# A change to a kernel

A Trainium2 kernel in raw Bass. Each change is traced through the code before it is run; then its result is given, and at the end why.

## The inputs

From the reference program:

~~~python
D_MODEL = 1024
BATCH = 1
SEQ = 1024
DEPTH = 2
DEC_BATCH = 8
DEC_SEQ = 8
PAST_LEN = 2048
PAGE_SIZE = 128
F32 = jnp.float32
N_EVEN = (DEPTH + 1) // 2
N_ODD = DEPTH // 2
GLA_HEADS = 4
GLA_DK = 64
GLA_DV = 128
GLA_GATE_RANK = 16
GLA_TAU = 16.0
GLA_CHUNK = 16
DSA_HEADS = 8
DSA_KV_HEADS = 2
DSA_GROUP = DSA_HEADS // DSA_KV_HEADS
HEAD_DIM = 64
IDX_HEADS = 8
IDX_DIM = 64
DSA_TOPK = 256
DSA_QBLOCK = 128
SWA_HEADS = 16
SWA_KV_HEADS = 4
SWA_GROUP = SWA_HEADS // SWA_KV_HEADS
WINDOW = 128
ROPE_THETA = 150000.0
D_FF = -(-8 * D_MODEL // (3 * 256)) * 256
ALPHA = (2.0 * DEPTH) ** 0.25
BETA = (8.0 * DEPTH) ** -0.25
LN_EPS = 1e-5
RMS_EPS = 1e-6
EVEN_COLS = (GLA_HEADS * GLA_DK, GLA_HEADS * GLA_DK, GLA_HEADS * GLA_DV, GLA_HEADS * GLA_DV, GLA_GATE_RANK,
             DSA_HEADS * HEAD_DIM, DSA_KV_HEADS * HEAD_DIM, DSA_KV_HEADS * HEAD_DIM,
             IDX_HEADS * IDX_DIM, IDX_DIM, IDX_HEADS)
EVEN_MIX = GLA_HEADS * GLA_DV + DSA_HEADS * HEAD_DIM
def setup_inputs(seed: int = 0) -> dict:
    key = jax.random.key(seed)
    ks = iter(jax.random.split(key, 32))
    nrm = lambda shape, scale: jax.random.normal(next(ks), shape, F32) * scale
    n_pages = PAST_LEN // PAGE_SIZE
    n_used = DEC_BATCH * n_pages
    n_pool = n_used + (n_used + 3) // 4
    perm = jax.random.permutation(next(ks), n_pool)
    page_table = perm[:n_used].reshape(DEC_BATCH, n_pages).astype(jnp.int32)
    return {
        "x_prompt": nrm((BATCH, SEQ, D_MODEL), 1.0),
        "x_sample": nrm((DEC_BATCH, DEC_SEQ, D_MODEL), 1.0),
        "cache_k": nrm((N_EVEN, n_pool, PAGE_SIZE, DSA_KV_HEADS, HEAD_DIM), 1.0),
        "cache_v": nrm((N_EVEN, n_pool, PAGE_SIZE, DSA_KV_HEADS, HEAD_DIM), 1.0),
        "cache_idx": nrm((N_EVEN, n_pool, PAGE_SIZE, IDX_DIM), 1.0),
        "state_gla": nrm((N_EVEN, DEC_BATCH, GLA_HEADS, GLA_DK, GLA_DV), 1.0),
        "state_swa_k": nrm((N_ODD, DEC_BATCH, WINDOW, SWA_KV_HEADS, HEAD_DIM), 1.0),
        "state_swa_v": nrm((N_ODD, DEC_BATCH, WINDOW, SWA_KV_HEADS, HEAD_DIM), 1.0),
        "page_table": page_table,
        "w_in_even": nrm((N_EVEN, D_MODEL, sum(EVEN_COLS)), D_MODEL ** -0.5),
        "gla_gate_w2": nrm((N_EVEN, GLA_GATE_RANK, GLA_HEADS * GLA_DK), GLA_GATE_RANK ** -0.5),
        "gla_gate_b": nrm((N_EVEN, GLA_HEADS * GLA_DK), 0.1),
        "gla_norm_g": 1.0 + nrm((N_EVEN, GLA_DV), 0.02),
        "w_out_even": nrm((N_EVEN, EVEN_MIX, D_MODEL), EVEN_MIX ** -0.5 * BETA),
        "w_in_odd": nrm((N_ODD, D_MODEL, sum(ODD_COLS)), D_MODEL ** -0.5),
        "swa_sinks": nrm((N_ODD, SWA_HEADS), 1.0),
        "w_out_odd": nrm((N_ODD, ODD_MIX, D_MODEL), ODD_MIX ** -0.5 * BETA),
        "ffn_w_gu": nrm((DEPTH, D_MODEL, 2 * D_FF), D_MODEL ** -0.5),
        "ffn_w_down": nrm((DEPTH, D_FF, D_MODEL), D_FF ** -0.5 * BETA),
        "ln_g": 1.0 + nrm((DEPTH, 2, D_MODEL), 0.02),
        "ln_b": nrm((DEPTH, 2, D_MODEL), 0.02),
    }
def setup_inputs(seed=0):
    import zlib
    import numpy as np
    out = dict(_drawn_inputs(seed))
    spreads = {}
    factors = {'gla_norm_g': 31.054,
     'swa_sinks': 8.0,
     'cache_k': 4.07,
     'cache_v': 3.288,
     'cache_idx': 3.466}
    for name, (base, spread) in spreads.items():
        noise = np.random.default_rng([zlib.crc32(name.encode()), seed]).standard_normal(out[name].shape)
        drawn = base * np.exp(spread * noise) if base else spread * noise
        out[name] = __import__('jax').numpy.asarray(drawn.astype(out[name].dtype))
    for name, factor in factors.items():
        out[name] = (out[name] * factor).astype(out[name].dtype)
    return out
~~~

## The kernel

This version passes the check below. Parts that the changes do not touch are left out, as marked.

~~~python
from contextlib import ExitStack
import math
import concourse.bass as bass
from concourse import mybir
ALU = mybir.AluOpType
ACT = mybir.ActivationFunctionType
AX_X = mybir.AxisListType.X
F32 = mybir.dt.float32
F32R = mybir.dt.float32r
BF16 = mybir.dt.bfloat16
I32 = mybir.dt.int32
U8 = mybir.dt.uint8
P = 128
# ... lines 14 to 87 left out
    link(nc.vector.tensor_scalar(below, x, thr, None, ALU.is_lt, ALU.add, accum_out=num))
# ... lines 89 to 91 left out
def even_in(nc, st, A, C, O, x_tile, H, Hs):
# ... lines 93 to 122 left out
    with ExitStack() as ctx:
# ... lines 124 to 131 left out
        ps = ctx.enter_context(nc.psum_tensor("ine_ps", [P, 8, 512], F32))
# ... lines 133 to 233 left out
        with ExitStack() as early, nc.Block() as block:
# ... lines 235 to 426 left out
            def _(dve):
# ... lines 428 to 486 left out
                link(nc.vector.tensor_tensor_scan(count, ones[:, 0:1].to_broadcast([P, LH]), equal, 0.0, ALU.mult, ALU.add))
# ... lines 488 to 493 left out
        gsb = lambda n, s, d=F32: ctx.enter_context(nc.sbuf_tensor(f"gla_{n}", s, d))
        gsem = lambda n: st.sem(f"gla_{n}")
        S = gsb("S", [P, 2, DV])
# ... lines 497 to 532 left out
        half = lambda h: slice(64 * (h % 2), 64 * (h % 2) + 64)
# ... lines 534 to 547 left out
        with nc.Block() as block:
# ... lines 549 to 590 left out
            def _(pe):
# ... lines 592 to 595 left out
                def gate_inputs(i):
                    r = rows(i)
                    nc.tensor.transpose(misc[0:16, 256:256 + r], tile_of(i)[0:r, C_GG:C_GG + 16], st.ident[0:r, 0:r]).then_inc(gg_done, 1)
# ... lines 599 to 620 left out
                def qk_transposes(i):
# ... lines 622 to 624 left out
                    for p in range(2):
                        nc.tensor.transpose(misc[:, p * P:p * P + r], T[0:r, C_GQ + p * P:C_GQ + (p + 1) * P], st.ident[0:r, 0:r])
                        last = nc.tensor.transpose(misc[:, (2 + p) * P:(2 + p) * P + r], T[0:r, C_GK + p * P:C_GK + (p + 1) * P],
                                                   st.ident[0:r, 0:r])
                    last.then_inc(t_done, 1)
                def level(i, l):
# ... lines 631 to 641 left out
                    for h in range(GLA_H):
                        kk = kT[half(h), s, h // 2, 0:r] if l == 0 else EE[half(h), s, l, h // 2, 0:r]
                        qq = qT[half(h), s, h // 2, 0:r] if l == 0 else EE[half(h), s, l, h // 2, 0:r]
                        last = nc.tensor.matmul(pair[0:r, h % 2, (h // 2) * P:(h // 2) * P + r], kk, qq, start=True, stop=True)
                    last.then_inc(lev_done, 1)
                def kin_transposes(i):
# ... lines 648 to 651 left out
                    for p in range(2):
                        last = nc.tensor.transpose(misc[0:r, p * P:(p + 1) * P], kin[:, p, 0:r], st.ident[:, :])
                    last.then_inc(kt_done, 1)
                def outputs(i):
# ... lines 656 to 660 left out
                    for h in range(GLA_H):
# ... lines 662 to 664 left out
                        if i < NT:
                            last = nc.tensor.matmul(o, qin[half(h), i % 2, h // 2, 0:r], S[half(h), h // 2, :],
                                                    start=False, stop=True)
                        else:
                            last = nc.tensor.matmul(o, oT[:, h % 2, h // 2, :], st.ident[:, :], start=False, stop=True)
                    last.then_inc(o_done, 1)
                def state_products(i, bank, kin_of):
                    T = tile_of(i)
                    for h in range(GLA_H):
                        last = nc.tensor.matmul(bank[half(h), (h // 2) * DV:(h // 2 + 1) * DV], kin_of(h // 2)[:, half(h)],
# ... lines 675 to 711 left out
                for h in range(GLA_H):
                    for b in range(DEC_BATCH):
                        last = nc.tensor.matmul(ps[:, 4 * (h % 2), (h // 2) * NS + 8 * b:(h // 2) * NS + 8 * b + 8],
                                                SS[half(h), b, h // 2, :], qin[half(h), NT % 2, h // 2, 8 * b:8 * b + 8],
# ... lines 716 to 836 left out
            def _(pool):
                projection = low_parts(pool, nc.gpsimd.tensor_tensor, CW, NCH, RING)
                def gate(i):
# ... lines 840 to 842 left out
                    nc.gpsimd.tensor_tensor(g4, g4, ng[0:r, :].unsqueeze(1).to_broadcast([r, 4, DV]), ALU.mult).then_inc(gate_done, 1)
# ... lines 844 to 873 left out
            def _(dve):
# ... lines 875 to 902 left out
                def take_level(i, l):
# ... lines 904 to 907 left out
                    for hf in range(2):
                        ins = nc.vector.copy_predicated(
                            A_sb[0:r, hf, :, 0:r], lev[0:r, l:l + 1, 0:r].to_broadcast([r, 2, r]),
                            pair[0:r, hf, 0:2 * P].rearrange("s (h t) -> s h t", h=2)[:, :, 0:r])
                    ins.then_inc(lev_used, 1)
                def decay_state(i, state, b, bank):
                    for p in range(2):
                        ins = nc.vector.scalar_tensor_tensor(
                            out=state[:, p, :], in0=state[:, p, :], scalar=final_decay(i, p, b),
                            in1=bank[:, p * DV:(p + 1) * DV], op0=ALU.mult, op1=ALU.add)
# ... lines 918 to 971 left out
def dsa_out(nc, st, A, C, O, YTs, hT, bias_ahead, KI, KT, IKT, heads_T, lent, causal):
# ... lines 973 to 1030 left out
    with ExitStack() as ctx:
        sb = lambda n, s, d=F32: ctx.enter_context(nc.sbuf_tensor(f"dsa_{n}", s, d))
# ... lines 1033 to 1046 left out
        Pb, PT = sb("P", [P, 2, SEQ]), sb("PT", [P, 2, NT, P])
# ... lines 1048 to 1051 left out
        ps = ctx.enter_context(nc.psum_tensor("dsa_ps", [P, 8, 512], F32))
# ... lines 1053 to 1065 left out
        half = lambda kv: slice(64 * kv, 64 * kv + 64)
# ... lines 1067 to 1072 left out
        def bank(name):
# ... lines 1074 to 1076 left out
        with nc.Block() as block:
# ... lines 1078 to 1115 left out
            def _(pe):
# ... lines 1117 to 1120 left out
                def query_transposes(name):
# ... lines 1122 to 1129 left out
                    for g in range(4):
                        last = nc.tensor.transpose(bank(name)[:, g * P:(g + 1) * P], T[:, g * P:(g + 1) * P], st.ident[:, :])
# ... lines 1132 to 1147 left out
                def dots(u):
                    _, t, h, c = u
                    n = min(512, (t + 1) * P - 512 * c)
                    nc.tensor.matmul(ps[:, dot_bank[u], 0:n], iqT[half(h % 2), h // 2, :],
                                     IKT[half(h % 2), 512 * c:512 * c + n], start=True, stop=True).then_inc(dot_done, 1)
                def scores(n):
# ... lines 1154 to 1167 left out
                    for c, (c0, w) in enumerate(cut):
                        for kv in range(2):
                            last = nc.tensor.matmul(ps[:, 2 * kv + c, 0:w], qTs[i % 2][half(kv), m, :],
                                                    KT[half(kv), c0:c0 + w], start=False, stop=True)
                            if c == len(cut) - 1:
                                last.then_inc(s_done, 1)
                def transpose_probs(i, n):
                    a = i * NH + n
                    pe.wait_ge(e_done, a + 1)
                    for c in range(ptg(i)):
                        slot_free(("p", i, n, c))
                        for j in range(4 * c, min(4 * c + 4, BLOCK[i] + 1)):
                            last = nc.tensor.transpose(bank(("p", i, n, c))[:, (j % 4) * P:(j % 4 + 1) * P],
                                                       Pb[:, a % 2, j * P:(j + 1) * P], st.ident[:, :])
# ... lines 1182 to 1193 left out
                def x_transposes(j):
                    r = rows(out_tile[j])
                    pe.wait_ge(norm_done, j + 1)
                    for hf in range(2):
                        slot_free(("x", j, hf))
                        for k in range(4):
                            kk = 4 * hf + k
                            last = nc.tensor.transpose(bank(("x", j, hf))[:, k * P:k * P + r],
                                                       X[0:r, j % RING_X, kk * P:(kk + 1) * P], st.ident[0:r, 0:r])
                        last.then_inc(t_done, 1)
                def y_transposes(i):
                    T = tile(i)
                    pe.wait_ge(y_done, i + 1)
                    for hf in range(2):
                        slot_free(("y", i, hf))
                        for k in range(4):
# ... lines 1210 to 1215 stand in the diff
                    if n >= 1:
                        values(*((i, 2 * m - 1) if m >= 1 else (i - 1, NH - 1)))
# ... lines 1218 to 1237 left out
                    values(i, 2 * m)
                    if m == 0 and i >= 1:
# ... lines 1240 to 1251 stand in the diff
                def query_copy(name):
                    kind, s = name
                    act.wait_ge(t_done, number[name] + 1)
                    to = iqT if kind == "iq" else qTs[s % 2]
                    nc.scalar.mul(to, bank(name).rearrange("p (a t) -> p a t", a=4), 1.0 if kind == "iq" else AS).then_inc(t_read, 1)
# ... lines 1257 to 1279 left out
                def copy_probs(i, n):
# ... lines 1281 to 1283 left out
                    for c in range(ptg(i)):
                        w = min(4, BLOCK[i] + 1 - 4 * c)
                        act.wait_ge(t_done, number[("p", i, n, c)] + 1)
                        nc.scalar.copy(PT[:, a % 2, 4 * c:4 * c + w, :],
                                       bank(("p", i, n, c))[:, 0:w * P].rearrange("p (a t) -> p a t", t=P)).then_inc(t_read, 1)
                def copy_x(j):
                    t = out_tile[j]
                    for hf in range(2):
                        act.wait_ge(t_done, number[("x", j, hf)] + 1)
                        nc.scalar.copy(hT[:, 4 * hf:4 * hf + 4, t * P:t * P + rows(t)],
                                       bank(("x", j, hf)).rearrange("p (k t) -> p k t", k=4)[:, :, 0:rows(t)]).then_inc(t_read, 1)
                def copy_y(i):
                    for hf in range(2):
# ... lines 1297 to 1299 left out
                        nc.scalar.copy(YT[:, i % 2, 4 * hf:4 * hf + 4, :],
                                       bank(("y", i, hf)).rearrange("p (a t) -> p a t", a=4)).then_inc(t_read, 1)
# ... lines 1302 to 1378 left out
            def _(dve):
                link = chained(dve, dch)
                link(nc.vector.tensor_scalar(identb[:, :], st.ident[:, :], NEG, None, ALU.mult))
# ... lines 1382 to 1431 left out
                def scaled_outputs(i):
# ... lines 1433 to 1436 left out
                    for kv in range(2):
                        ins = nc.vector.tensor_tensor(
                            T[:, T_DQ + kv * 256:T_DQ + (kv + 1) * 256].rearrange("p (g d) -> p g d", g=4),
                            ps[:, 6, kv * 256:(kv + 1) * 256].rearrange("p (g d) -> p g d", g=4),
                            rs[:, kv::2].unsqueeze(2).to_broadcast([P, 4, HD]), ALU.mult)
# ... lines 1442 to 1471 left out
def dsa_sample(nc, st, A, C, O, Hs, XT, bias_ahead, KI, prompt_KT, IKT, heads_T, lent, causal):
# ... lines 1473 to 1481 left out
    with ExitStack() as ctx:
        sb = lambda n, s, d=F32: ctx.enter_context(nc.sbuf_tensor(f"smp_{n}", s, d))
# ... lines 1484 to 1496 left out
        Pb, PT = sb("P", [P, LK]), sb("PT", [P, PAGES + 1, P])
# ... lines 1498 to 1503 left out
        ps = ctx.enter_context(nc.psum_tensor("smp_ps", [P, 8, 512], F32))
# ... lines 1505 to 1535 left out
        with nc.Block() as block:
# ... lines 1537 to 1573 left out
            def _(pe):
                I64 = st.ident[0:NS, 0:NS]
# ... lines 1576 to 1581 left out
                for f in range(2):
                    for t in range(4):
                        last = nc.tensor.transpose(ps[:, 3 + f, t * P:(t + 1) * P], KI[:, 4 * f + t, 0:P], st.ident[:, :])
                    last.then_inc(ix_done, 1)
                for a in range(AHEAD):
                    for g in range(4):
                        last = nc.tensor.transpose(ps[:, 5 + a, g * P:(g + 1) * P], IQ[:, a, g * P:(g + 1) * P], st.ident[:, :])
# ... lines 1589 to 1609 left out
                def keys_T(p):
                    for b in (2 * p, 2 * p + 1):
                        pe.wait_ge(k_in[b % 4], 16 * PAGES * (b // 4 + 1))
                        for q in range(4):
# ... lines 1614 to 1616 left out
                            for j in range(4):
                                last = nc.tensor.transpose(ps[:, 5 + g % 2, j * P:(j + 1) * P], Kp[b % 4][:, 4 * q + j, :],
                                                           st.ident[:, :])
# ... lines 1620 to 1624 left out
                for p in range(NP_):
# ... lines 1626 to 1645 left out
                    for c in range(5):
# ... lines 1647 to 1649 left out
                        for j in range(4 * c, min(4 * c + 4, PAGES + 1)):
                            n = P if j < PAGES else DEC_SEQ
                            last = nc.tensor.transpose(ps[0:n, 5 + g % 2, (j % 4) * P:(j % 4 + 1) * P],
                                                       Pb[:, j * P:j * P + n], st.ident[:, :])
                        last.then_inc(pt_done, 1)
                    if p == NP_ - 1:
                        pe.wait_ge(more_in, 32)
                        for a in range(2):
                            for g in range(4):
                                last = nc.tensor.transpose(ps[:, 2 + a, g * P:(g + 1) * P], IQ[:, a, g * P:(g + 1) * P], st.ident[:, :])
# ... lines 1660 to 1691 left out
                for f in range(2):
                    pe.wait_ge(pt_copied, 5 * NP_)
                    for t in range(4):
                        last = nc.tensor.transpose(ps[:, 5 + f, t * P:(t + 1) * P], KI[:, 4 * f + t, W_KI:W_KI + P], st.ident[:, :])
# ... lines 1696 to 1702 left out
            def _(act):
# ... lines 1704 to 1717 left out
                for d, (a, h, c) in enumerate(dots):
# ... lines 1719 to 1725 left out
                    if d == ONE - 1:
                        act.wait_ge(weights, 1)
                        for hh in range(8):
                            nc.scalar.activation(diag[:, hh, :], st.ident[:, :], ACT.Copy, scale=iws[:, 1, hh:hh + 1]).then_inc(diag_made, 1)
# ... lines 1730 to 1765 left out
                for h in range(8):
                    nc.scalar.activation(first_diag[:, h, :], st.ident[:, :], ACT.Copy, scale=iws[:, AHEAD, h:h + 1]).then_inc(fd_made, 1)
# ... lines 1768 to 1785 left out
            def _(dve):
# ... lines 1787 to 1832 left out
                for p in range(NP_):
# ... lines 1834 to 1844 left out
                    for b2 in range(2):
                        for kv in range(2):
                            r = slice(64 * b2 + 32 * kv, 64 * b2 + 32 * kv + 32)
                            ins = nc.vector.tensor_scalar(yq[r, p, :], ps[r, 7, kv * HD:(kv + 1) * HD], rs[r, 0:1],
# ... lines 1849 to 1854 stand in the diff
        self.pos = {i: n for n, i in enumerate(order)}
        self.nc, self.X = nc, X
        self.src = [bcast_rows(A["ln_g"][l, which], D), bcast_rows(A["ln_b"][l, which], D)]
        sb = lambda n, s: ctx.enter_context(nc.sbuf_tensor(f"{tag}_{n}", s, F32))
# ... lines 1859 to 1900 left out
def ffn_up(nc, st, w, tag, q, side):
    S_B11, S_B21, S_T1, S_T2, S_T3, S_T4, S_B22 = range(7)
# ... lines 1903 to 1908 left out
    with ExitStack() as ctx:
        sem = lambda n: st.sem(f"{tag}_{n}")
        sb = lambda n, s, d=F32: ctx.enter_context(nc.sbuf_tensor(f"{tag}_{n}", s, d, side=side))
        def plain_and_low():
            shapes = (("q", [P, KD, NTOK]), ("e", [P, 3, KH, HALF_T]), ("wlo", [P, 2, 7, KH, P]))
            with ExitStack() as plain:
                full = [plain.enter_context(nc.sbuf_tensor(f"{tag}_{n}_full", d, F32, side=side)) for n, d in shapes]
            return full, [sb(n, d, F32R) for n, d in shapes]
        (_, e, w_t), (q_lo, e_lo, w_lo) = plain_and_low()
        x_hi = sb("x_hi", [P, 7, KH, HALF_T], F32R)
        u2, u3 = sb("u2", [P, 2, HALF_T]), sb("u3", [P, 2, HALF_T])
        raw = sb("raw", [P, 2, 2, KD, P])
# ... lines 1921 to 1927 stand in the diff
        sum1, sum2, sum3, prod1, prod2 = (sem(n) for n in ("sum1_done", "sum2_done", "sum3_done", "prod1_done", "prod2_done"))
        xhi_done, xlo_done = [sem(f"xhi{o}") for o in range(7)], [sem(f"xlo{o}") for o in range(7)]
        pair_made, pair_out = sem("pair_made"), [sem(f"pair_out{k}") for k in range(CR)]
# ... lines 1931 to 1939 left out
        PRODUCTS = [(S_B11, X_A11, A_BANK), (S_B21, X_A12, C_BANK), (S_T1, X_S1, B_BANK), (S_T2, X_S2, A_BANK),
# ... lines 1941 to 1953 left out
        def t_sums(j):
# ... lines 1955 to 1957 left out
            return [(T(S_T1), b12, b11), (T(S_T2), b22, T(S_T1)), (T(S_T3), b22, b12), (T(S_T4), b21, T(S_T2))]
        def make_t_sums(eng, op, j):
            eng.wait_ge(w_in[j % 2], 32 * (j // 2 + 1))
            for n, (out, x, y) in enumerate(t_sums(j)):
                if j >= 2:
                    eng.wait_ge(mm_done, product_end(j - 2, S_T1 + n, 1))
# ... lines 1964 to 1971 left out
        with nc.Block() as block:
            @block.sync
            def _(sp):
# ... lines 1975 to 1999 left out
                    sp.wait_ge(prod1, 2 * (j + 1))
                    sp.dma_start(st.a_dram[j, :, 0:HALF_T], u2[:, j % 2, :]).then_inc(a_out[j % 2], 16)
# ... lines 2002 to 2009 stand in the diff
                                pe.wait_ge(copied, 6 * j + h + 1)
                            elif s == S_T3:
                                pe.wait_ge(copied, 6 * j + 2 + h + 1)
# ... lines 2013 to 2020 left out
                            elif j >= 1 and s == S_T1:
                                pe.wait_ge(sum3, 2 * (j - 1) + h + 1)
                            begins = s in (S_B11, S_B21, S_T1)
                            for k in range(KH):
# ... lines 2025 to 2028 left out
                                for n, (wp, xp) in enumerate(((wh, xh), (wh, xl), (wl, xh))):
                                    last = nc.tensor.matmul(ps[:, bank + h, 0:TOK2], wp, xp, start=(begins and k == 0 and n == 0),
# ... lines 2031 to 2033 left out
            def _(act):
                def w_part(j, s):
# ... lines 2036 to 2038 left out
                    if S_T1 <= s <= S_T4:
                        act.wait_ge(t_made, 4 * j + s - S_T1 + 1)
# ... lines 2041 to 2065 left out
                w_part(0, S_T1)
                take(0, S_B11, x1)
                w_part(0, S_T2)
# ... lines 2069 to 2075 left out
                for j in range(KF):
# ... lines 2077 to 2084 left out
                    if j == 0:
                        take(0, S_T2, u2[:, 0, :])
                        take(0, S_T3, u3[:, 0, :])
                    if more:
                        w_part(j + 1, S_T1)
                        w_part(j + 1, S_T2)
# ... lines 2091 to 2094 left out
                    if j >= 1:
                        take(j, S_T2, u2[:, j % 2, :])
# ... lines 2097 to 2145 left out
            def _(dve):
                def w_part(j, s):
                    dve.wait_ge(hi_done, 7 * j + s + 1)
                    if s == S_T1 or s == S_T2:
                        dve.wait_ge(t_made, 4 * j + (2 if s == S_T1 else 4))
# ... lines 2151 to 2187 left out
                w_part(0, S_T1)
# ... lines 2189 to 2193 left out
                w_part(0, S_T2)
# ... lines 2195 to 2201 left out
                for j in range(KF):
# ... lines 2203 to 2210 left out
                    if more:
                        w_part(j + 1, S_T1)
                        w_part(j + 1, S_T2)
# ... lines 2214 to 2223 left out
def ffn_down(nc, st, A, l, tag, XT, y_out, a_out, pairs_out):
    KH2, HT, HN, RB, RW, RA, TAIL = KF // 2, HALF_A, D // 2, 6, 4, 4, 3
    S_BANK = 7
# ... lines 2227 to 2261 left out
    def place_add(key, tile, half):
        nonlocal count
        add_before[key] = touched.get((tile, half), 0)
        count += 1
        add_at[key] = touched[(tile, half)] = count
# ... lines 2267 to 2275 left out
    with ExitStack() as ctx:
        sb = lambda n, s, d=F32: ctx.enter_context(nc.sbuf_tensor(f"{tag}_{n}", s, d))
# ... lines 2278 to 2285 left out
        ps = ctx.enter_context(nc.psum_tensor(f"{tag}_ps", [P, 8, 512], F32))
        s_ps = s_sum[:, 0:HN // NS, :].rearrange("p a b -> p (a b)")
        ln = LayerNorm(st, ctx, f"{tag}_ln", l, 1, X, A, NORM_ORDER)
# ... lines 2289 to 2300 left out
        def bank(p, t):
            return (4 * p + t) % 7
        with nc.Block() as block:
# ... lines 2304 to 2378 left out
            def _(pe):
                def tile_step(p, k, t):
                    n = p * KH2 + k
                    for j, (ap, wp) in enumerate(((a_hi, w_hi), (a_lo, w_hi), (a_hi, w_lo))):
                        last = nc.tensor.matmul(ps[:, bank(p, t), :], ap[:, n % RB, t * P:t * P + P], wp[:, n % RB, :],
                                                start=(k == 0 and j == 0), stop=(k == KH2 - 1 and j == 2), skip_group_check=True)
                    return last
                def sample_step(p, k):
# ... lines 2387 to 2392 left out
                    nc.tensor.matmul(ps[:, S_BANK, :], s_a[:, slot, k, :], w_hi[:, n % RB, :], start=begins, stop=False,
                                     skip_group_check=True)
                    return nc.tensor.matmul(ps[0:NS, S_BANK, :], s_a[:, slot, k, 0:NS], w_lo[:, n % RB, :], start=False, stop=ends,
                                            skip_group_check=True)
                def fold_sample(n):
                    pe.wait_ge(fold_made, 1)
                    pe.wait_ge(s_copied, n)
                    nc.tensor.matmul(ps[0:NS, S_BANK, :], fold[:, :], s_ps, start=True, stop=True).then_inc(s_folded, 1)
                def transposes(i):
                    pe.wait_ge(ln.norm_done, ln.pos[i] + 1)
                    for h in range(2):
# ... lines 2404 to 2407 left out
                            pe.wait_ge(added, last_add[(NPROD - 2, 1 + j)])
                        for k in range(4):
                            kk = 4 * h + k
# ... lines 2411 to 2416 stand in the diff
                        pe.wait_ge(w_split, n + 1)
                        pe.wait_ge(a_split, n + 1)
                        if p == NPROD - 1 and k >= KH2 - TAIL:
# ... lines 2420 to 2434 left out
                for t in range(4):
                    for k in range(KH2 - TAIL, KH2):
                        last = tile_step(NPROD - 1, k, t)
                    last.then_inc(tile_done, 1)
                    if XT is not None and t < 3:
# ... lines 2440 to 2445 stand in the diff
                def split(n):
                    if n in w_sum_at:
                        act.wait_ge(w_sum_done, w_sum_at[n] + 1)
# ... lines 2449 to 2460 left out
                def take_sample():
                    nc.scalar.copy(s_ps, ps[:, S_BANK, :]).then_inc(s_copied, 1)
# ... lines 2463 to 2547 left out
            def _(dve):
# ... lines 2549 to 2557 left out
                def take(p, t):
# ... lines 2559 to 2562 left out
                    for h, c, sign in INTO[p]:
# ... lines 2564 to 2569 left out
                        add((p, t, h, c), 4 * h + t, c, sign, ps[:, bank(p, t), :])
# ... lines 2571 to 2573 left out
                def add_sample(c):
# ... lines 2575 to 2577 left out
                    add(("s", c), NT, c, ADD, ps[0:NS, S_BANK, :])
# ... lines 2579 to 2590 left out
                nc.vector.tensor_tensor(fold[:, :], st.ident[:, 0:NS], st.ident[:, NS:P], ALU.add).then_inc(fold_made, 1)
# ... lines 2592 to 2640 left out
def odd_in_projection(nc, st, A, C, w, XT, H, window):
# ... lines 2642 to 2647 left out
    with ExitStack() as ctx:
        sb = lambda n, s, d=F32, **kw: ctx.enter_context(nc.sbuf_tensor(f"{tag}_{n}", s, d, **kw))
# ... lines 2650 to 2655 left out
        ps = ctx.enter_context(nc.psum_tensor(f"{tag}_ps", [P, 8, 512], F32))
# ... lines 2657 to 2670 left out
        with nc.Block() as block:
            @block.sync
            def _(sp):
# ... lines 2674 to 2686 left out
                        sp.dma_start(sink[:, :], bass.AP(A["swa_sinks"].tensor, 0, [[1, 16], [0, DEC_SEQ], [1, 1]]),
                                     allow_slow_non_contiguous=True).then_inc(window_in, 16)
# ... lines 2689 to 2694 stand in the diff
                        pe.wait_ge(w_split, g + 1)
                        if c == 0:
                            pe.wait_ge(x_split, k + 1)
# ... lines 2698 to 2735 left out
            def _(dve):
                def rotate_cos(c, b):
                    wait_evac(dve, NB * c + b)
                    for i in range(2 * b, min(2 * b + 2, TILES)):
                        if c >= 1:
                            dve.wait_ge(rot_done, TILES * (c - 1) + i + 1)
                        nc.vector.tensor_tensor(xc[0:rows(i), i, :, :, :].rearrange("p h f d -> p (h f) d"),
                                                lanes(i, c).rearrange("p h f d -> p (h f) d"),
                                                cs[0:rows(i), i:i + 1, :].to_broadcast([rows(i), 8, 32]), ALU.mult).then_inc(rot_c, 1)
# ... lines 2745 to 2763 left out
            def _(pool):
                pool.wait_ge(cin, 32)
                for c in range(ROT):
                    for i in range(TILES):
# ... lines 2768 to 2773 left out
                        nc.gpsimd.tensor_tensor(xs[0:r, n % 2, :, :, :].rearrange("p h f d -> p (h f) d"),
                                                x4.rearrange("p h f d -> p (h f) d"),
                                                sn[0:r, i:i + 1, :].to_broadcast([r, 8, 32]), ALU.mult).then_inc(rot_s, 1)
# ... lines 2777 to 2781 left out
def swa_out(nc, st, A, C, O, H, YTs, hT):
    NU, NO = 4, TILES
    out_tile = [NT] + list(range(NT))
    half = lambda v: slice(64 * v, 64 * v + 64)
# ... lines 2786 to 2806 left out
    with ExitStack() as ctx:
        sb = lambda n, s, d=F32: ctx.enter_context(nc.sbuf_tensor(f"odd_{n}", s, d))
# ... lines 2809 to 2816 left out
        Pb, PT, YT = sb("P", [P, 2, 4, 2 * P]), sb("PT", [P, 2, 8, P]), sb("YT", [P, 2, KD, P])
        ps = ctx.enter_context(nc.psum_tensor("odd_ps", [P, 8, 512], F32))
# ... lines 2819 to 2827 left out
        def bank(name):
# ... lines 2829 to 2837 left out
        with nc.Block() as block:
# ... lines 2839 to 2865 left out
            def _(pe):
# ... lines 2867 to 2870 left out
                def q_and_k(i):
# ... lines 2872 to 2874 left out
                    for hf in range(2):
                        slot_free(("q", i, hf))
                        for j in range(4):
                            last = nc.tensor.transpose(bank(("q", i, hf))[:, j * P:(j + 1) * P],
                                                       T[:, SQ + (4 * hf + j) * P:SQ + (4 * hf + j + 1) * P], st.ident[:, :])
                        last.then_inc(t_done, 1)
                    slot_free(("k", i))
                    for m in range(2):
                        last = nc.tensor.transpose(bank(("k", i))[:, m * P:(m + 1) * P],
                                                   T[:, SK + m * P:SK + (m + 1) * P], st.ident[:, :])
                    last.then_inc(t_done, 1)
                def scores(i, u):
# ... lines 2887 to 2895 left out
                    for v in range(2):
                        nc.tensor.matmul(o2[v].rearrange("p (a n) -> p a n", a=2), identb[:, :],
                                         band[:, k0:k0 + w].unsqueeze(1).to_broadcast([P, 2, w]), start=True, stop=False,
                                         skip_group_check=True)
                    for g2 in range(2):
                        for v in range(2):
                            last = nc.tensor.matmul(o2[v][:, g2 * w:(g2 + 1) * w], qT[half(v), i % 2, 4 * m + 2 * b + g2, :],
                                                    KT[half(v), m, c0:c0 + w], start=False, stop=True, skip_group_check=True)
                    last.then_inc(s_done, 1)
                def transpose_probs(i, u):
                    U, nb = NU * i + u, blocks(i)
                    pe.wait_ge(e_done, U + 1)
                    for v in range(2):
                        slot_free(("p", i, u, v))
                        for g2 in range(2):
                            for b in range(nb):
                                c = g2 * nb + b
                                last = nc.tensor.transpose(bank(("p", i, u, v))[:, c * P:(c + 1) * P],
                                                           Pb[:, U % 2, 2 * v + g2, b * P:(b + 1) * P], st.ident[:, :])
# ... lines 2915 to 2930 left out
                def y_transposes(i, m):
                    pe.wait_ge(y_done, 2 * i + m + 1)
                    slot_free(("y", i, m))
                    for k in range(4):
                        last = nc.tensor.transpose(bank(("y", i, m))[:, k * P:(k + 1) * P],
                                                   H[:, i, SQ + (4 * m + k) * P:SQ + (4 * m + k + 1) * P], st.ident[:, :])
# ... lines 2937 to 2951 left out
                def x_transposes(j):
                    r = rows(out_tile[j])
                    pe.wait_ge(norm_done, j + 1)
                    for hf in range(2):
                        slot_free(("x", j, hf))
                        for k in range(4):
                            kk = 4 * hf + k
# ... lines 2959 to 2964 stand in the diff
                scores(0, 1)
                for i in range(NT):
                    for u in range(NU):
# ... lines 2968 to 2982 left out
                y_transposes(NT - 1, 1)
                for u in range(NU):
# ... lines 2985 to 2990 stand in the diff
                op(dst, src).then_inc(t_dve if on_dve(name) else t_act, 1)
            def read_q(eng, op, i, hf):
                slot_read(eng, op, ("q", i, hf), qT[:, i % 2, 4 * hf:4 * hf + 4, :],
                          bank(("q", i, hf)).rearrange("p (a t) -> p a t", a=4))
            def read_probs(eng, op, i, u, v):
# ... lines 2996 to 2998 left out
                slot_read(eng, op, ("p", i, u, v), PT[:, U % 2, 4 * v:4 * v + n, :],
                          bank(("p", i, u, v))[:, 0:n * P].rearrange("p (a t) -> p a t", t=P))
            def read_y(eng, op, i, m):
                if i >= 2:
                    eng.wait_ge(mm_done, 2 * i)
                slot_read(eng, op, ("y", i, m), YT[:, i % 2, 4 * m:4 * m + 4, :],
                          bank(("y", i, m)).rearrange("p (a t) -> p a t", a=4))
            def read_x(eng, op, j, hf):
                t = out_tile[j]
                slot_read(eng, op, ("x", j, hf), hT[:, 4 * hf:4 * hf + 4, t * P:t * P + rows(t)],
                          bank(("x", j, hf)).rearrange("p (k t) -> p k t", k=4)[:, :, 0:rows(t)])
            @block.scalar
            def _(act):
# ... lines 3012 to 3039 left out
                slot_read(act, copy, ("k", 0), KT[:, :, 0:P], bank(("k", 0))[:, 0:2 * P].rearrange("p (a t) -> p a t", a=2))
                exps(0, 0)
                exps(0, 1)
                for i in range(NT):
                    for u in range(NU):
                        read_probs(act, copy, i, u, 1)
                        if u == 1 and i + 1 < NT:
                            read_q(act, copy, i + 1, 1)
                            slot_read(act, copy, ("k", i + 1), KT[:, :, (i + 1) * P:(i + 2) * P],
                                      bank(("k", i + 1))[:, 0:2 * P].rearrange("p (a t) -> p a t", a=2))
# ... lines 3050 to 3076 left out
            def _(dve):
# ... lines 3078 to 3080 left out
                link(copy(identb[:, :], st.ident[:, :]))
# ... lines 3082 to 3104 left out
                def normalise(i, m):
# ... lines 3106 to 3111 left out
                    for v in range(2):
                        r4 = rs[:, i % 2, m8].rearrange("p (b v g) -> p b v g", b=2, v=2)[:, :, v, :]
                        ins = nc.vector.tensor_tensor(
                            H[:, i, SQ + 512 * m + 256 * v:SQ + 512 * m + 256 * v + 256].rearrange("p (b g d) -> p b g d", b=2, g=2),
                            ps[:, 6, 256 * v:256 * v + 256].rearrange("p (b g d) -> p b g d", b=2, g=2),
                            r4.unsqueeze(3).to_broadcast([P, 2, 2, HD]), ALU.mult)
# ... lines 3118 to 3166 left out
def swa_sample(nc, st, A, O, H, XT, window):
# ... lines 3168 to 3170 left out
    with ExitStack() as ctx:
        sb = lambda n, s, d=F32: ctx.enter_context(nc.sbuf_tensor(f"sws_{n}", s, d))
# ... lines 3173 to 3178 left out
        Pb, PT = sb("P", [P, NB, NK]), sb("PT", [P, NB, P])
        PTn = sb("PTn", [DEC_SEQ, NB, P])
        ps = ctx.enter_context(nc.psum_tensor("sws_ps", [P, 8, 512], F32))
# ... lines 3182 to 3187 left out
        with nc.Block() as block:
# ... lines 3189 to 3199 left out
            def _(pe):
                I64 = st.ident[0:NS, 0:NS]
# ... lines 3202 to 3206 left out
                for b in range(0, NB, 2):
                    g = b // 2
                    if g >= 2:
                        pe.wait_ge(k_copied, g - 1)
                    for j in range(4):
# ... lines 3212 to 3217 stand in the diff
                for b in range(NB):
                    nc.tensor.matmul(score(b), identb[:, :], band[:, :], start=True, stop=False, skip_group_check=True)
                    for m in range(2):
                        last = nc.tensor.matmul(score(b)[64 * m:64 * m + 64, :],
# ... lines 3222 to 3233 stand in the diff
                    for m in range(2):
                        r, c = slice(64 * m, 64 * m + 64), (b % 4) * P + 64 * m
                        o = ps[:, b // 4, c:c + 64]
                        nc.tensor.matmul(o, Vb[:, b, m * P:(m + 1) * P], PT[:, b, r], start=True, stop=False)
# ... lines 3238 to 3243 stand in the diff
                        for m in range(2):
                            src = ps[64 * v:64 * v + 64, half, :].rearrange("d (b m w g o q) -> d m w o g b q", b=4, m=2, w=2, g=2, o=2)
                            dst = XT[64 * odd:64 * odd + 64, 4 * m + 2 * v:4 * m + 2 * v + 2, 32 * half:32 * half + 32]
# ... lines 3247 to 3280 left out
            def _(dve):
                link = chained(dve, dch)
                link(nc.vector.memset(qz[:, :, :, :, :, :], 0.0))
                link(nc.vector.tensor_copy(identb[:, :], st.ident[:, :]))
# ... lines 3285 to 3296 left out
                nc.vector.tensor_tensor(Pb[:, :, :], Pb[:, :, :], rs[:, :].unsqueeze(2).to_broadcast([P, NB, NK]),
# ... lines 3298 to 3303 left out
def even_end(nc, st, A, hT, hs, y_out):
# ... lines 3305 to 3307 left out
    XT = place.enter_context(nc.sbuf_tensor("XT_odd", [P, KD, NTOK], F32, side="right"))
# ... lines 3309 to 3311 left out
def rest(nc, st, A, C, O, hT, hs):
    def y_rows(t0, t1):
        both = ((0, SEQ, O[0][0]), (SEQ, NTOK, O[1].rearrange("b s d -> (b s) d")))
# ... lines 3315 to 3318 left out
    with ExitStack() as mix:
        H = mix.enter_context(nc.sbuf_tensor("H1", [P, TILES, SCOLS], F32))
        window = [mix.enter_context(nc.sbuf_tensor(f"window_{n}", sh, F32)) for n, sh in (
# ... lines 3322 to 3324 left out
        hT = hs.enter_context(nc.sbuf_tensor("hT_odd", [P, KD, NTOK], F32, side="right"))
        YTs = mix.enter_context(nc.sbuf_tensor("YT_sample", [P, KD, NS], F32))
# ... lines 3327 to 3334 left out
class State:
    def __init__(self, nc, ctx):
        self.nc, self.ctx = nc, ctx
# ... lines 3338 to 3351 left out
    def sbuf(self, name, shape, dt=F32):
        return self.ctx.enter_context(self.nc.sbuf_tensor(name, shape, dt))
def build(nc, A, C, O):
    with ExitStack() as ctx:
        st = State(nc, ctx)
        st.ident = st.sbuf("ident", [P, P])
        s_c = st.sem("const_in")
        with nc.Block() as block:
            @block.sync
            def _(sp):
                sp.dma_start(st.ident[:, :], C["ident"]).then_inc(s_c, 16)
# ... lines 3363 to 3368 left out
        with ExitStack() as mix:
            Hs = mix.enter_context(nc.sbuf_tensor("Hs", [P, C_END], F32))
            with ExitStack() as mixp:
                H = mixp.enter_context(nc.sbuf_tensor("H", [P, NT, C_DK], F32))
                even_in(nc, st, A, C, O, x_rows, H, Hs)
                st.end_phase()
            YTs = ys.enter_context(nc.sbuf_tensor("YT_sample0", [P, KD, NS], F32, side="right"))
            bias_ahead = ys.enter_context(nc.sbuf_tensor("bias_ahead", [P, AHEAD, SEQ], BF16, side="right"))
            KI = ys.enter_context(nc.sbuf_tensor("prompt_KI", [P, NT, C_DQ - C_IK], F32, side="right"))
            KT, IKT = (ys.enter_context(nc.sbuf_tensor(f"prompt_{n}", [P, SEQ], F32, side="right")) for n in ("KT", "IKT"))
            heads_T = ys.enter_context(nc.sbuf_tensor("prompt_heads_T", [P, 2, 4, P], F32, side="right"))
            lent = ys.enter_context(nc.sbuf_tensor("prompt_scores", [P, PAGES, P], F32, side="right"))
            causal = ys.enter_context(nc.sbuf_tensor("prompt_causal", [P, P], F32, side="right"))
# ... lines 3382 to 3384 left out
        hT = hs.enter_context(nc.sbuf_tensor("hT_even", [P, KD, NTOK], F32))
# ... lines 3386 to 3395 left out
def shape_constants():
    import numpy as np
    c = {"ident": np.eye(128, dtype=np.float32)}
# ... lines 3399 to 3458 left out
~~~

## The check

Each version is built for the chip and then run in the instruction-level simulator with its race detector on. The run must end, and the outputs must be finite and agree with the reference within bounds. A version can fail by a data race, a semaphore race, a deadlock, NaN or inf, wrong values, a read of memory that it has not written, or a refusal by the build. The simulator fills memory that was never written with NaN and refuses most reads of bytes that still belong to an earlier tile. The race detector takes semaphore waits and drains, with what follows from them, as order. Queue order serves between TensorE's matmuls and transposes, except in the row-tile case below; on another engine it does not order a compute instruction's write after an earlier compute instruction's read, whatever the distance. It also counts as data races, when nothing orders them, two engines on one PSUM bank and 32-partition quadrant, reads included; two matmuls from different row tiles of one tiling mode into one bank and quadrant; and two Pool instructions in which different Q7 cores both read or both write the same 16 partitions, the cores being counted from each operand's start partition. A wait on an engine's compute instruction covers its earlier compute instructions. Most reads of SBUF or PSUM bytes last written under another tensor's name are refused, padding included.

## Change 1, to the kernel above

~~~diff
--- before.py
+++ after.py
@@ -1210,6 +1210,7 @@
                             c0 = (T_GR, T_DQ)[hf] + k * P
                             last = nc.tensor.transpose(bank(("y", i, hf))[:, k * P:(k + 1) * P], T[:, c0:c0 + P], st.ident[:, :])
                         last.then_inc(t_done, 1)
+                clock_products(nc, st, ps[:, 6, :], 10)
                 scores(0)
                 for n, (i, m) in enumerate(UNITS):
                     transpose_probs(i, 2 * m)
@@ -1240,12 +1241,14 @@
                         y_transposes(i - 1)
                 values(NT - 1, NH - 1)
                 out_part(NT - 1, 1, 4)
+                clock_products(nc, st, ps[:, 0, :], 16)
                 y_transposes(NT - 1)
                 out_part(NT, 0, 0)
                 out_part(NT, 0, 4)
                 x_transposes(NT - 1)
                 out_part(NT, 1, 0)
                 out_part(NT, 1, 4)
+                clock_products(nc, st, ps[:, 0, :], 27)
                 x_transposes(NT)
             @block.scalar
             def _(act):
@@ -1849,6 +1852,11 @@
                                                           None, ALU.mult)
                     ins.then_inc(y_done, 1)
                 search_step(steps[-1])
+def clock_products(nc, st, bank, n):
+    half = st.ident[:, :].bitcast(BF16)
+    out = bank.rearrange("p (a n) -> p a n", a=2)
+    for _ in range(n):
+        nc.tensor.matmul(out, half[:, 0:P], half.unsqueeze(1).to_broadcast([P, 2, 2 * P]), start=True, stop=True)
 class LayerNorm:
     def __init__(self, st, ctx, tag, l, which, X, A, order=tuple(range(TILES))):
         nc = st.nc
@@ -1921,7 +1929,7 @@
         w_hi = sb("whi", [P, 2, 7, KH, P], F32R)
         x1, sg2 = sb("x1", [P, HALF_T]), sb("sg2", [P, HALF_T])
         pair = sb("pair", [P, CR, CW])
-        ps = ctx.enter_context(nc.psum_tensor(f"{tag}_ps", [P, 6, 512], F32))
+        ps = ctx.enter_context(nc.psum_tensor(f"{tag}_ps", [P, 8, 512], F32))
         w_in, a_out = [sem(f"w_in{k}") for k in range(2)], [sem(f"a_out{k}") for k in range(2)]
         t_made, hi_done, lo_done, mm_done = sem("t_made"), sem("whi_done"), sem("wlo_done"), sem("product_done")
         copied, gate1, gate2 = sem("copied"), sem("gate1_done"), sem("gate2_done")
@@ -2002,8 +2010,13 @@
                 sp.wait_ge(a_out[0], 32 * (KF // 2))
             @block.tensor
             def _(pe):
+                clock_products(nc, st, ps[:, 6, :], 28)
                 for j in range(KF):
                     for s, x, bank in PRODUCTS:
+                        if j == 0 and s == S_T1:
+                            clock_products(nc, st, ps[:, 6, :], 16)
+                        elif j == 1 and s == S_T2:
+                            clock_products(nc, st, ps[:, 6, :], 12)
                         pe.wait_ge(lo_done, 7 * j + s + 1)
                         for h in range(2):
                             if s == S_T2:
@@ -2411,6 +2424,7 @@
                             last = nc.tensor.transpose(ps[:, j % 2, k * P:k * P + r], X[0:r, i, kk * P:(kk + 1) * P],
                                                        st.ident[0:r, 0:r])
                         last.then_inc(t_done, 1)
+                clock_products(nc, st, ps[:, 6, :], 36)
                 for p in range(NPROD):
                     for k in range(KH2):
                         n = p * KH2 + k
@@ -2440,6 +2454,7 @@
                         transposes((2, 3, NT)[t])
                 if XT is not None:
                     for i in range(4, NT):
+                        clock_products(nc, st, ps[:, 6, :], 9)
                         transposes(i)
             @block.scalar
             def _(act):
@@ -2689,6 +2704,7 @@
                 sp.wait_ge(window_in, 64)
             @block.tensor
             def _(pe):
+                clock_products(nc, st, ps[:, 7, :], 34)
                 for c in range(NCH):
                     for k in range(KD):
                         g = KD * c + k
@@ -2959,6 +2975,7 @@
                             last = nc.tensor.transpose(bank(("x", j, hf))[:, k * P:k * P + r],
                                                        X[0:r, j % 4, kk * P:(kk + 1) * P], st.ident[0:r, 0:r])
                         last.then_inc(t_done, 1)
+                clock_products(nc, st, ps[:, 7, :], 10)
                 pe.wait_ge(const_ready, 1)
                 q_and_k(0)
                 scores(0, 0)
@@ -2985,6 +3002,7 @@
                     products(NT, u)
                     if u == 1:
                         x_transposes(NT - 1)
+                clock_products(nc, st, ps[:, 0, :], 27)
                 x_transposes(NT)
             def slot_read(eng, op, name, dst, src):
                 eng.wait_ge(t_done, number[name] + 1)
@@ -3212,6 +3230,9 @@
                         last = nc.tensor.transpose(ps[:, 6 + g % 2, j * P:(j + 1) * P],
                                                    Kb[:, b + j // 2, (j % 2) * P:(j % 2 + 1) * P], st.ident[:, :])
                     last.then_inc(k_done, 1)
+                    if g == 1:
+                        clock_products(nc, st, ps[:, 5, :], 8)
+                clock_products(nc, st, ps[:, 5, :], 2)
                 pe.wait_ge(k_copied, NB // 2 + 1)
                 pe.wait_ge(q_copied, 3)
                 pe.wait_ge(ready, 1)
@@ -3222,12 +3243,14 @@
                                                 qz[:, b, m, :, :, :].rearrange("d v g q -> d (v g q)"), KT[:, b, m, :],
                                                 start=False, stop=True, skip_group_check=True)
                 last.then_inc(s_done, 1)
+                clock_products(nc, st, ps[:, 5, :], 30)
                 pe.wait_ge(p_scaled, 1)
                 for b in range(NB):
                     nc.tensor.transpose(ps[:, 3 + b // 4, (b % 4) * P:(b % 4 + 1) * P], Pb[:, b, 0:P], st.ident[:, :])
                 for b in range(NB):
                     last = nc.tensor.transpose(ps[0:DEC_SEQ, 6 + b // 4, (b % 4) * P:(b % 4 + 1) * P], Pb[:, b, P:NK], st.ident[:, :])
                 last.then_inc(pt_done, 1)
+                clock_products(nc, st, ps[:, 5, :], 4)
                 pe.wait_ge(pt_copied, 2)
                 pe.wait_ge(vn_in, 16 * NB)
                 for b in range(NB):
@@ -3238,6 +3261,7 @@
                         last = nc.tensor.matmul(o, Vn[:, b, m * P:(m + 1) * P], PTn[:, b, r], start=False, stop=True)
                     if b % 4 == 3:
                         last.then_inc(o_done, 1)
+                clock_products(nc, st, ps[:, 5, :], 12)
             def place_heads(op, half, done):
                 for v in range(2):
                     for odd in range(2):
~~~

### Trace

**Step 1. Hunks in order.**
- dsa_out, PE start: 10 products into `ps[:, 6, :]` before `scores(0)`.
- dsa_out, tail: 16 and 27 products into bank 0, before `y_transposes(NT - 1)` and `x_transposes(NT)`.
- New `clock_products`: matmuls on `st.ident` bitcast to BF16, with no semaphore.
- ffn_up: `ps` grows from 6 to 8 banks.
- ffn_up PE: 28 products at the start, 16 at j=0 `S_T1`, 12 at j=1 `S_T2`, all in bank 6.
- ffn_down PE: 36 into bank 6 before the product loop.
- ffn_down tail: 9 into bank 6 before each `transposes(i)`, i = 4..NT-1, when `XT` is given.
- odd_in_projection: 34 into bank 7 at the start.
- swa_out: 10 into bank 7 at the start, 27 into bank 0 before `x_transposes(NT)`.
- swa_sample: 8, 2, 30, 4 and 12 into bank 5.

**Step 2. Are the helper's operands legal and finite?** `ident` is [128,128] fp32, so the bitcast view is [128,256] bf16. The stationary operand `half[:, 0:P]` is 128 by 128. The moving operand is broadcast to [128,2,256], which is 512 columns. The output is `bank.rearrange("p (a n) -> p a n", a=2)`, [128,2,256] fp32: 2048 bytes, exactly one bank. The fp32 word 1.0 splits into bf16 0 and 1.0, and 0.0 into two zeros, so everything is finite. The bytes are written under the name `ident` by the DMA `sp.dma_start(st.ident[:, :], C["ident"])` in `build`, and the view keeps that tensor. The operands close as legal. Each product has `start=True`. The Trainium skill's page on PSUM says this clears the bits of only the output's bank and written quadrants, so open groups in other banks keep theirs.

**Step 3. dsa_out start, bank 6.** Bank 6 is read by `scaled_outputs` on DVE (`ps[:, 6, kv * 256:(kv + 1) * 256]`). Before `scores(0)` no product of this block has been issued, so no reader of the block has anything to take there. Later writes by PE follow in its queue.

**Step 4. dsa_out tail, bank 0.** Bank 0 holds scores for kv=0, c=0 (`ps[:, 2 * kv + c, 0:w]`). Could the last reader still be active? `transpose_probs` has `pe.wait_ge(e_done, a + 1)`, and every unit's probabilities are transposed before its `values`, so the exponentials of the final unit precede `values(NT - 1, NH - 1)` and the new line. Whether `bank(name)`, `dot_bank` or `out_part` also use bank 0 there is in lines left out; nothing printed shows it.

**Step 5. ffn_up.** `PRODUCTS` and `ps[:, bank + h, 0:TOK2]` worked within 6 banks, so bank 6 is new and has no reader in the printed code. Eight banks of 2 KiB fill the 16 KiB of a partition. The other phases each hold an 8-bank tensor in their own `ExitStack`, so none outlives its phase beside this one. The mid-loop calls stand ahead of a wait and change no semaphore count. This closes on the printed lines.

**Step 6. ffn_down start, bank 6.** `bank(p, t)` is `(4 * p + t) % 7`. For p=0 the banks are 0..3; for p=1 they are 4, 5, 6, 0, so bank 6 is first filled at p=1, t=2. The 36 products run before any of that, and the first `tile_step` there has `start=True` at k=0. No DVE reader exists yet.

**Step 7. ffn_down tail: who owns bank 6 then?** The number of products is needed. In `transposes`, the output is `ps[:, j % 2, ...]`, guarded by `pe.wait_ge(added, last_add[(NPROD - 2, 1 + j)])`. For those readers to be the ones of banks 0 and 1, `4 * (NPROD - 2) + 1` must be 0 modulo 7; NPROD = 7 gives 4*5+1 = 21, bank 0, and 22, bank 1. It also matches the seven-product scheme. So the last product is p = 6, with banks (24+t) % 7:
- t=0: 3
- t=1: 4
- t=2: 5
- t=3: 27 % 7 = 6

The tail is `for t in range(4): ... last = tile_step(NPROD - 1, k, t)`, then `last.then_inc(tile_done, 1)`, and transposes only under `if XT is not None and t < 3:`. By hand:
- t=0: bank 3 finishes, then `transposes(2)`.
- t=1: bank 4, then `transposes(3)`.
- t=2: bank 5, then `transposes(NT)`.
- t=3: bank 6 finishes and `tile_done` is raised; no transposes follow.

Immediately next comes `if XT is not None:`, `for i in range(4, NT):`, and now `clock_products(nc, st, ps[:, 6, :], 9)` at i=4. This writes all 512 columns and all four quadrants of bank 6.

**Step 8. Does any wait order that write after the reader?** The reader is `take(6, 3)` on DVE, with `add((p, t, h, c), 4 * h + t, c, sign, ps[:, bank(p, t), :])`, which reads `ps[:, 6, :]` once the tile is done. The helper contains no wait. The `pe.wait_ge(ln.norm_done, ln.pos[i] + 1)` that would matter for tile 4 and up is inside `transposes(i)`, after the nine products. Waits made by `transposes(2)`, `(3)` and `(NT)` lie before the t=3 matmuls in the queue, hence cannot cover an add that needs those matmuls' result. The TensorE queue orders matmul against matmul but says nothing about DVE. So the dummy write and the DVE read of bank 6 are unordered on every schedule. The skill's page on PSUM states that a TensorE write and a VectorE read on one bank and quadrant at once collide, and the dummy data may also replace the sums before they are taken. `XT` decides whether this branch runs, and the printed code keeps a full tail for it; the layer that feeds the odd layer's `XT_odd` takes it.

**Step 9. Remaining places.** In odd_in_projection and swa_out the start products precede every PE product of the block, so bank 7 has no reader yet. swa_out's bank 0 at the end depends on left-out lines. In swa_sample the printed PE targets are banks 0, 1, 3, 4, 6 and 7; the query transposes and `score(b)` are left out, so bank 5's freedom is not fully shown, and nothing printed contradicts it.

**Step 10. Weighing.** The ffn_down tail is the certain fault: PE overwrites bank 6 while DVE has yet to read product 6, tile 3, with no wait between them. Wrong values could result as well, but the race detector flags the unordered pair first. The forecast is a data race on PSUM bank 6 in `ffn_down`.

Verdict before the run: it fails with a data race (chance of passing: 4 in 100).

### Result

The version failed with a data race.

~~~text
PsumBankConflict: PSUM bank conflict (core 0): DVE READ(ffn0d_ps) and the earlier PE WRITE(ffn0d_ps) both use PSUM bank 6, partitions 0-31, and nothing orders them: the earlier instruction is PE instruction #10015 and engine DVE is only synchronized with PE instructions through #9993.
Prior Instruction I-22421 :  PE Matmult out=[dt.float32@ffn0d_ps_set+3072:[[4096, 128], [1, 512]]] in=[dt.bfloat16@ident_set:[[256, 128], [0, 2], [1, 256]], dt.bfloat16@ident_set:[[256, 128], [1, 128]]] start_tensor_calc=True stop_tensor_calc=True tile_size=(128, 128) tile_position=(0, 0) 
Current Instruction I-23626 : DVE TensorTensor wait:S[ffn0d_added]>=45 out=[dt.float32@ffn0d_X_set+7680:[[9216, 128], [1, 512]]] in=[dt.float32@ffn0d_X_set+7680:[[9216, 128], [1, 512]], dt.float32@ffn0d_ps_set+3072:[[4096, 128], [1, 512]]] op=AluOpType.add  update:S[ffn0d_added]++1
~~~

## Trying a fix

Steps 7 and 8 found this fault. PE `#10015` is a tail clock product into bank 6 (`+3072`). `I-23626` is the DVE add of product 6, tile 3: `ffn0d_X_set+7680` is X tile 7, columns from 512. DVE knows PE only through `#9993`.

~~~diff
--- before.py
+++ after.py
@@ -2454,6 +2454,7 @@
                         transposes((2, 3, NT)[t])
                 if XT is not None:
+                    pe.wait_ge(added, last_add[(NPROD - 2, 3)])
                     for i in range(4, NT):
-                        clock_products(nc, st, ps[:, 6, :], 9)
+                        clock_products(nc, st, ps[:, 2, :], 9)
                         transposes(i)
             @block.scalar
~~~

Product 6 fills banks 3 to 6 and the transposes use banks 0 and 1, so bank 2 was last filled by product 5, tile 3. The new wait orders the clock products after that tile's adds, which need nothing from the tail. No count or space changes. The key (5, 3) and its count rest on left-out lines. Later bank 0 and bank 5 calls in `swa_out` and `swa_sample` may still hide a fault. Chance of passing: 84 in 100.

The patched version passed the check.

The run confirms the order: bank 2 passes behind the wait on `last_add[(NPROD - 2, 3)]`. This cures the fault in the simulator; the patched version was not run on a chip. As the forecast says, the key and its count rest on left-out lines. The wait may repeat order that `norm_done` already gives. All the products stay.

## Why change 1 failed

The deciding rule is the one on the Trainium skill's page on PSUM: TensorE and VectorE may not use one bank and quadrant at once. In the base kernel nothing printed wrote bank 6 after the last product: the transposes that followed used banks 0 and 1, behind `added`. A chip would be harmed too, by a collision or by sums overwritten with `start=True` products.

The trace in hindsight. Steps 7 and 8 decided it, and both hold. NPROD = 7 in step 7 was inferred from the `added` guard, not printed; bank 6 in the message agrees.

Steps 4 and 9 left bank 0 in `dsa_out` and `swa_out`, and bank 5 in `swa_sample`, open on left-out lines; the patched version keeps those calls, so the simulator accepts them. Step 5's bank 6 in `ffn_up` passes as well.

To carry over. When filler matmuls are put into a PSUM bank, find that bank's last access by another engine at that point of the loop, and check that a wait which covers that access, directly or through other order, stands before the filler on the TensorE queue, not after it.
